# A change to a kernel

A Trainium2 kernel in Tile. Each change is traced through the code before it is run; then its result is given, and at the end why.

## The inputs

From the reference program:

~~~python
D_MODEL = 2048
BATCH = 1
SEQ = 256
DEPTH = 1
DEEPNORM_ALPHA = (2.0 * DEPTH) ** 0.25
DEEPNORM_BETA = (8.0 * DEPTH) ** -0.25
LN_EPS = 1e-5
RMS_EPS = 1e-6
ROPE_THETA = 10000.0
NEG_INF = -1e30
Q_BLOCK = 128
D_FF = 5632
FFN_RES_WEIGHT = 0.5
MLA_HEADS = 8
MLA_Q_RANK = 512
MLA_KV_RANK = 256
MLA_NOPE_DIM = 128
MLA_ROPE_DIM = 64
MLA_V_DIM = 128
NSA_HEADS = 8
NSA_KV_HEADS = 2
NSA_HEAD_DIM = 128
NSA_GROUP = NSA_HEADS // NSA_KV_HEADS
CMP_BLOCK = 32
CMP_STRIDE = 16
CMP_HIDDEN = 256
SEL_BLOCK = 64
SEL_TOPK = 16
WINDOW = 512
N_BRANCH = 3
FORCE_BONUS = 1e4
MIX_WIDTH = MLA_HEADS * MLA_V_DIM + NSA_HEADS * NSA_HEAD_DIM
NSA_KV_WIDTH = NSA_KV_HEADS * NSA_HEAD_DIM
IN_SIZES = (MLA_Q_RANK, MLA_KV_RANK, MLA_ROPE_DIM, NSA_HEADS * NSA_HEAD_DIM,
            NSA_KV_WIDTH, NSA_KV_WIDTH, NSA_KV_WIDTH, NSA_KV_WIDTH, NSA_KV_WIDTH, NSA_KV_WIDTH,
            N_BRANCH * NSA_HEADS)
IN_COLS = sum(IN_SIZES)
kernel_name = "hybrid_mla_nsa_macaron_deepnorm"
~~~

The reference program's inputs, by name, type and shape:

~~~text
x: float32 [1, 256, 2048]
ffn1_w_gate: float32 [1, 2048, 5632]
ffn1_w_up: float32 [1, 2048, 5632]
ffn1_w_down: float32 [1, 5632, 2048]
ln1_g: float32 [1, 2048]
ln1_b: float32 [1, 2048]
w_in: float32 [1, 2048, 3416]
mla_q_norm_g: float32 [1, 512]
mla_w_uq: float32 [1, 512, 1536]
mla_kv_norm_g: float32 [1, 256]
mla_w_ukv: float32 [1, 256, 2048]
nsa_gate_b: float32 [1, 24]
nsa_cmp_pe_k: float32 [1, 32, 128]
nsa_cmp_w1_k: float32 [1, 4096, 256]
nsa_cmp_w2_k: float32 [1, 256, 128]
nsa_cmp_pe_v: float32 [1, 32, 128]
nsa_cmp_w1_v: float32 [1, 4096, 256]
nsa_cmp_w2_v: float32 [1, 256, 128]
w_out: float32 [1, 2048, 2048]
ln2_g: float32 [1, 2048]
ln2_b: float32 [1, 2048]
ffn2_w_gate: float32 [1, 2048, 5632]
ffn2_w_up: float32 [1, 2048, 5632]
ffn2_w_down: float32 [1, 5632, 2048]
ln3_g: float32 [1, 2048]
ln3_b: float32 [1, 2048]
~~~

## The kernel

This version passes the check below. Parts that the changes do not touch are left out, as marked.

~~~python
import math
from contextlib import ExitStack
import numpy as np
import concourse.bass as bass
import concourse.tile as tile
from concourse import mybir
from concourse._compat import with_exitstack
from concourse.masks import make_identity
F32 = mybir.dt.float32
F32R = mybir.dt.float32r
AF = mybir.ActivationFunctionType
OP = mybir.AluOpType
AX = mybir.AxisListType
PSUM = bass.MemoryType.PSUM
P = 128
D = 2048
S = 256
NT = S // P
FF = 5632
KD = D // P
NCH = 512
ALPHA = 2.0 ** 0.25
LN_EPS = 1e-5
RMS_EPS = 1e-6
NEG = -1e30
HD = 128
QR, KVR, RD = 512, 256, 64
NCMP = 15
CB, CS = 32, 16
O_CKV, O_KR, O_Q, O_KC, O_KS, O_KW, O_G = 512, 768, 832, 1856, 2368, 2880, 3392
KT = 2
HEAD, SPARE = 8, 2
NM = 8
NW = 9
GATE, GATE7 = (0, 1, 2, 3, 4, 5, 6, 7), (2, 4, 5)
UP, UP7 = (0, 1, 3, 2, 4, 6, 5, 7), (1, 2, 4, 5)
LATE = (0, 3, 1, 6, 2, 4, 5, 7)
DOWN, DOWN7 = (4, 0, 1, 5, 2, 3, 6, 7), (0, 1, 2, 3)
FIRST = ("kn", "km", "lm", "ln")
DFF, DLAST, DTR, DEV, DLN, DSM = 4, 2, 7, 2, 4, 4
@with_exitstack
def layer(ctx: ExitStack, tc: tile.TileContext, a: dict, out: bass.AP):
    nc = tc.nc
    PE, V, A, G = nc.tensor, nc.vector, nc.scalar, nc.gpsimd
    const = ctx.enter_context(tc.tile_pool(name="const", bufs=1))
    rawp = ctx.enter_context(tc.tile_pool(name="rawp", bufs=5))
    sump = ctx.enter_context(tc.tile_pool(name="sump", bufs=3))
    hip = ctx.enter_context(tc.tile_pool(name="hip", bufs=6))
    lop = ctx.enter_context(tc.tile_pool(name="lop", bufs=6))
    tp = ctx.enter_context(tc.tile_pool(name="tp", bufs=16))
    work = ctx.enter_context(tc.tile_pool(name="work", bufs=2))
    att = ctx.enter_context(tc.tile_pool(name="att", bufs=1))
    stat = ctx.enter_context(tc.tile_pool(name="stat", bufs=3))
    bank = ctx.enter_context(tc.tile_pool(name="bank", bufs=8, space=PSUM))
    f = lambda t: t.bitcast(F32)
    W = {n: (a.get(n), (k // P) // KT, w) for n, (k, w) in _CHUNKS.items()}
    W2 = {n: (a[n + "_2"], (FF if "down" in n else D) // P // KT) for n in _PAIRED}
    def am(dt=F32):
        return att.tile([P, 8, P], dt, name="m", bufs=NM)
    def am2(dt=F32):
        m = am(dt)
        return m[:, 0:4, :], m[:, 4:8, :]
    def wk(shape):
        w = work.tile([P, NCH], F32, name="w", bufs=NW)
        if len(shape) == 3:
            return w[:, :shape[1] * shape[2]].rearrange("p (a b) -> p a b", a=shape[1])
        return w
    def bcast(src, n):
        return bass.AP(tensor=src.tensor, offset=src.offset, ap=[[0, P], [1, n]])
    def split(hi, lo, src):
        A.copy(hi, src)
        V.tensor_tensor(lo, src, f(hi), op=OP.subtract)
    def mm3(ps, x, wh, wl, first, last):
        xh, xl = x
        PE.matmul(ps, xh, wh, start=first, stop=False)
        PE.matmul(ps, xh, wl, start=False, stop=False)
        PE.matmul(ps, xl, wh, start=False, stop=last)
    lanes, now, flags, held = {}, [0], {}, [False]
    def until(*names):
        while any(n not in flags or flags[n] > now[0] for n in names):
            yield 1
    def flag(*name):
        flags[name] = now[0] + DEV
    def spawn(gen, lane=None):
        lanes.setdefault(lane if lane is not None else object(), []).append([now[0], gen])
    def steps():
        for q in list(lanes):
            while lanes[q] and lanes[q][0][0] <= now[0]:
                d = next(lanes[q][0][1], None)
                if d is not None:
                    lanes[q][0][0] = now[0] + d
                else:
                    lanes[q].pop(0)
                    if lanes[q]:
                        lanes[q][0][0] = now[0]
            if not lanes[q]:
                del lanes[q]
    def tick(n):
        for _ in range(n):
            now[0] += 1
            steps()
    def drain(*which):
        while any(q in lanes for q in which) if which else lanes:
            tick(1)
    turn = [0]
    def new_raw():
        turn[0] += 1
        return (sump if turn[0] % 8 >= 5 else rawp).tile([P, KT, NCH], F32, name="sum" if turn[0] % 8 >= 5 else "raw")
    ahead = {}
    def load(w, c, pc, spare=False):
        if (id(w), c, pc[0]) in ahead:
            return ahead.pop((id(w), c, pc[0]))
        ap, pairs, n = w[:3]
        paired = len(w) > 3
        k0, kn = pc[0], len(pc)
        assert pc == list(range(k0, k0 + kn)) and k0 // KT == pc[-1] // KT
        r0 = (c * pairs + k0 // KT) * P
        raw = new_raw()
        order = list(range(kn))
        if paired:
            r0 = (c // 2 * pairs + k0 // KT) * P
            src = w[3][r0:r0 + P].rearrange("p (i j n) -> p i j n", i=2, j=2)[:, :, c % 2, :]
            if c % 2:
                order = order[::-1]
            if kn < KT:
                at = k0 % KT if c % 2 == 0 else 1 - k0 % KT
                src = src[:, at:at + 1]
            nc.sync.dma_start(raw[:, :kn, :n], src)
        else:
            nc.sync.dma_start(raw[:, :kn, :n], ap[r0:r0 + P].rearrange("p (k n) -> p k n", k=KT)[:, k0 % KT:k0 % KT + kn])
        if spare:
            out = []
            for j in range(kn):
                hi, lo = (m.rearrange("p a b -> p (a b)")[:, :n] for m in am2(F32R))
                split(hi, lo, raw[:, j, :n])
                out.append((hi, lo))
            return [out[j] for j in order]
        hi = hip.tile([P, KT, NCH], F32R, name="whi")
        lo = lop.tile([P, KT, NCH], F32R, name="wlo")
        split(hi[:, :kn, :n], lo[:, :kn, :n], raw[:, :kn, :n])
        return [(hi[:, j, :n], lo[:, j, :n]) for j in order]
    def new_bank():
        return bank.tile([P, NCH], F32, name="bank")
    def gemm(x, w, c, ks, finish, head=0, tail=0, spare=0, first=KT, each=None, nxt=None):
        n = w[2]
        ps = [new_bank()[:, :n] for _ in range(NT)]
        pcs, i = [], 0
        while i < len(ks):
            step = first if i < KT else KT
            pcs.append(ks[i:i + step])
            i += step
        def go(t, pc, wp):
            for k, (hi, lo) in zip(pc, wp):
                mm3(ps[t], x(k, t), hi, lo, k == ks[0], k == ks[-1])
        mid = [pcs[i:i + 1] for i in range(head, len(pcs) - tail)]
        at = 0
        for r in ([pcs[:head]] if head else []) + mid + ([pcs[len(pcs) - tail:]] if tail else []):
            end = r[-1] is pcs[-1]
            held = []
            for pc in r:
                held.append((pc, load(w, c, pc, at == 0 and len(held) < spare)))
                go(0, *held[-1])
                if len(r) > 1:
                    tick(1)
            if end:
                if nxt:
                    ahead[id(nxt[0]), nxt[1], nxt[2]] = load(nxt[0], nxt[1], [nxt[2] + j for j in range(KT)])
                finish(0, ps[0])
            for h in held:
                go(1, *h)
                if len(r) > 1:
                    tick(1)
            if end:
                finish(1, ps[1])
            if len(r) == 1:
                tick(2)
            if each:
                each(at)
            at += 1
    def gemm2(x, xs, kps, seven, w, cp, finish, each=None, head=0, pre=None):
        src, pairs = W2[w]
        B, todo = {}, []
        s_at = [n for n, i in enumerate(kps) if i in seven]
        for i in kps:
            k, l = 2 * i, 2 * i + 1
            if i in seven:
                todo.append((i, [("p1", (k, 0), "kn"), ((0, 1), 3, "lm"), ((0, 0), (l, 0), "ln"), ("p5", 0, "t1"),
                                 ("p7", 2, "t3"), ("p6", 1, "t2"), ((1, 0), (l, 1), "t4")]))
            else:
                ops = {"kn": (k, 0), "lm": (l, 1), "ln": (l, 0), "km": (k, 1)}
                todo.append((i, [((t, ops[name][1]), (ops[name][0], t), name)
                                 for name in (FIRST if pre and not todo else ops) for t in range(NT)]))
        first, last = {}, {}
        for i, ops in todo:
            for o, op in enumerate(ops):
                first.setdefault(op[0], (i, o))
                last[op[0]] = (i, o)
        rest, heads = {}, []
        def weights(at, i):
            rows = src[(cp * pairs + i) * P:(cp * pairs + i + 1) * P]
            new = (lambda: rawp.tile([P, KT, NCH], F32, name="raw")) if seven else new_raw
            a_, b_ = new(), new()
            wt = {}
            def new_parts():
                if head and at == 0:
                    return [am(F32R).rearrange("p (k a) b -> p k (a b)", k=KT) for _ in range(2)]
                return hip.tile([P, KT, NCH], F32R, name="whi"), lop.tile([P, KT, NCH], F32R, name="wlo")
            def parts(v, names):
                n = len(names)
                hi, lw = new_parts()
                split(hi[:, :n], lw[:, :n], v[:, :n])
                for j in range(n):
                    wt[names[j]] = (hi[:, j], lw[:, j])
# ... lines 214 to 229 left out
            if i in seven:
                t13, t24 = (sump.tile([P, KT, NCH], F32, name="sum") for _ in range(2))
# ... lines 232 to 238 left out
        def mul(i, o, b, xp, name, wt):
            if b not in B:
                B[b] = new_bank()
            xp = sl(xs[i], xp) if isinstance(xp, int) else x(*xp)
            mm3(B[b], xp, *wt[name], first[b] == (i, o), last[b] == (i, o))
        for at, (i, ops) in enumerate(todo):
# ... lines 245 to 247 left out
            if at < head:
# ... lines 249 to 253 left out
                heads.append((i, ops, wt))
                if at == head - 1:
                    for i, ops, wt in heads:
                        for o, (b, xp, name) in enumerate(ops):
# ... lines 258 to 262 left out
            for o, (b, xp, name) in enumerate(ops):
                mul(i, o, b, xp, name, wt)
                if o == 3:
                    tick(1)
            if s_at and at == s_at[-1]:
                p1, q, u, z = (wk([P, NCH]) for _ in range(4))
                A.copy(p1, B["p1"])
                V.tensor_tensor(q, B["p6"], p1, op=OP.add)
                V.tensor_tensor(u, B["p7"], q, op=OP.add)
                V.tensor_tensor(q, B["p5"], q, op=OP.subtract)
                V.tensor_tensor(z, B["p5"], u, op=OP.subtract)
                rest = {(0, 0): p1, (0, 1): q, (1, 0): u, (1, 1): z}
            held[0] = bool(s_at) and s_at[0] - 1 <= at <= s_at[-1]
            tick(1)
            if each:
                each(at)
        for b in [(t, j) for t in range(NT) for j in range(2)]:
            if rest:
                V.tensor_tensor(rest[b], B[b], rest[b], op=OP.add)
            finish(*b, rest.get(b, B[b]))
    def new_T():
        return (tp.tile([P, 4, P], F32R, name="thi"), tp.tile([P, 4, P], F32R, name="tlo"))
    def sl(pair, j):
        return pair[0][:, j, :], pair[1][:, j, :]
    ident = const.tile([P, P], F32, name="ident")
    make_identity(nc, ident)
    y = [const.tile([P, D], F32, name=f"y{t}") for t in range(NT)]
    xT = {(kc, t): None for kc in range(4) for t in range(NT)}
    def sums(v):
        x11, x12, x21, x22 = v
        s = wk([P, 4, P])
        V.tensor_tensor(s[:, 0], x21, x22, op=OP.subtract)
        V.tensor_tensor(s[:, 1], s[:, 0], x11, op=OP.subtract)
        V.tensor_tensor(s[:, 2], x11, x21, op=OP.subtract)
        V.tensor_tensor(s[:, 3], s[:, 1], x12, op=OP.add)
        return s
    def parts(s):
        hl = am2(F32R)
        split(*hl, s)
        return hl
    xs0 = {}
    def load_x(k, n=2):
        raw = new_raw()[:, 0, :].rearrange("p (k n) -> p k n", k=KT)
        nc.sync.dma_start(raw[:, :n, :], a["xT"][k // KT * P:(k // KT + 1) * P, k % KT * S:(k % KT + n) * S]
                          .rearrange("p (k n) -> p k n", n=S))
        for t in range(NT):
            if k % 4 == 0:
                xT[k // 4, t] = new_T()
            hi, lo = xT[k // 4, t]
            j = k % 4
            split(hi[:, j:j + n, :], lo[:, j:j + n, :], raw[:, :n, t * P:(t + 1) * P])
        if k // KT in UP7:
            xs0[k // KT] = parts(sums([raw[:, j, t * P:(t + 1) * P] for t in range(NT) for j in range(2)]))
    def load_consts():
        c = {}
        kept = sum(w for n, w in _PACK if n[:2] != "w2")
        pack = const.tile([P, kept], F32, name="pack")
        nc.sync.dma_start(pack, a["pack"][:, :kept])
        at = 0
# ... lines 322 to 326 left out
        c["gate_b"] = const.tile([P, 24], F32, name="gate_b")
        G.dma_start(c["gate_b"], bcast(a["nsa_gate_b"], 24))
        z = const.tile([P, S], F32, name="cmask")
# ... lines 330 to 333 left out
        one = const.tile([P, NT, NCMP], F32, name="vmask")
        G.memset(one, 1.0)
        zero = const.tile([P, NT, NCMP], F32, name="nmask")
# ... lines 337 to 341 left out
        mh = const.tile([P, 1], F32, name="mhalf")
        G.memset(mh, -0.5)
        c["mhalf"] = mh
        return c
    def ffn(name, x, xs, done, begin=None, after=None, late=()):
        wg, wu, wd = (W[name + n] + (W2[name + n][0],) for n in ("_w_gate", "_w_up", "_w_down"))
        groups = [[0, 1, 2, 3], [4, 5, 6, 7], [8, 9, 10]]
        late = list(late)
        hT, hS, hs, sg = {}, {}, {}, {}
        def trans(cs, ready, want=()):
            for c in cs:
                v, sums_too = [], c in want
# ... lines 354 to 371 left out
        def gate(c0):
            def fin(t, j, r):
                A.activation(r, r, AF.Silu)
                sg[c0 + j, t] = r
            if c0:
                gemm2(x, xs, GATE, GATE7, name + "_w_gate", c0 // 2, fin)
                return
            def first(t, j, ps):
                sg[j, t] = wk([P, NCH])
                A.activation(sg[j, t], ps, AF.Silu)
            def rest(at):
                if begin and at == 7:
                    cst.update(load_consts())
# ... lines 385 to 388 left out
        def up(c0):
            def fin(t, j, r):
                hs[c0 + j, t] = sg[c0 + j, t]
                V.tensor_tensor(hs[c0 + j, t], r, sg[c0 + j, t], op=OP.mult)
            gemm2(x, xs, LATE if c0 in (4, 8) else UP, UP7, name + "_w_up", c0 // 2, fin, each=after if c0 == 0 else None)
            spawn(trans((c0, c0 + 1), now[0] + DFF, (0, 1, 4, 5, 9)), "T")
        def last():
            def fin(t, j, r):
                if j == 0:
                    A.activation(r, r, AF.Silu)
# ... lines 399 to 402 left out
            spawn(trans((10,), now[0] + DLAST), "T")
        def down(gi):
            grp = groups[gi]
            ks = list(range(grp[0] * 4, (grp[-1] + 1) * 4))
            xh = lambda k, t: sl(hT[k // 4, t], k % 4)
            def fin(t, n, ps):
                yc = y[t][:, n * NCH:(n + 1) * NCH]
                if gi == 0:
# ... lines 411 to 430 left out
    def rstd_of(v, eps):
        r = stat.tile([P, 1], F32, name="rstd")
        V.tensor_scalar(r, v, eps, None, op0=OP.add)
        G.tensor_tensor(r, r, cst["mhalf"], op=OP.pow)
        return r
    def ln_stats(t, n):
        if n == 0:
            st[t] = stat.tile([P, 4, 6], F32, name=f"bn{t}", bufs=1)
        V.bn_stats(st[t][:, n, :], y[t][:, n * NCH:(n + 1) * NCH])
    def norm_T(src, gcol, bcol, dst, k0):
        pt = new_bank().rearrange("p (a b) -> p a b", a=4)
        nj = src.shape[1] // P
        for j in range(nj):
            PE.transpose(pt[:, j, :], src[:, j * P:(j + 1) * P], ident)
        v = wk([P, 4, P])
        for j in range(nj):
            k = k0 + j
            if bcol is None:
                V.tensor_scalar(v[:, j, :], pt[:, j, :], gcol[:, k:k + 1], None, op0=OP.mult)
            elif j % 2:
                A.activation(v[:, j, :], pt[:, j, :], AF.Identity, bias=bcol[:, k:k + 1], scale=gcol[:, k:k + 1])
            else:
                V.tensor_scalar(v[:, j, :], pt[:, j, :], gcol[:, k:k + 1], bcol[:, k:k + 1], op0=OP.mult, op1=OP.add)
        split(dst[0][:, :nj, :], dst[1][:, :nj, :], v[:, :nj, :])
        return v
    def ln_rows(t, eps):
        mv = stat.tile([P, 2], F32, name="mv")
        V.bn_aggr(mv, st[t].rearrange("p a b -> p (a b)"))
        return mv[:, 0:1], rstd_of(mv[:, 1:2], eps)
    def ln(t, name, eps, x, xs=None):
        yc = [y[t][:, n * NCH:(n + 1) * NCH] for n in range(4)]
        with tc.high_priority():
            mu, r = ln_rows(t, eps)
            mr = stat.tile([P, 1], F32, name="mr")
            V.scalar_tensor_tensor(mr, mu, -1.0, r, op0=OP.mult, op1=OP.mult)
            for n in range(4):
                if n % 2 == 0:
                    V.tensor_scalar(yc[n], yc[n], mu, r, op0=OP.subtract, op1=OP.mult)
                else:
                    A.activation(yc[n], yc[n], AF.Identity, bias=mr, scale=r)
        yield DLN
        for n in range(4):
            x[n, t] = new_T()
            v = norm_T(yc[n], cst[name + "_g"], cst[name + "_b"], x[n, t], 4 * n)
            for j in range(2):
                if xs is not None and 2 * n + j in UP7:
                    xs.setdefault(2 * n + j, []).extend(v[:, 2 * j + i, :] for i in range(2))
            yield 1
    def ln_res(name, n):
        g, b = wk([P, NCH]), wk([P, NCH])
        G.dma_start(g, bcast(a[name + "_g"][0, n * NCH:(n + 1) * NCH], NCH))
        G.dma_start(b, bcast(a[name + "_b"][0, n * NCH:(n + 1) * NCH], NCH))
        for t in range(NT):
            yc = y[t][:, n * NCH:(n + 1) * NCH]
            V.tensor_tensor(yc, yc, g, op=OP.mult)
            V.tensor_tensor(yc, yc, b, op=OP.add)
    def ln_out(t, eps, gb):
        mu, r = ln_rows(t, eps)
        for n in range(4):
            cs = slice(n * NCH, (n + 1) * NCH)
            yc = y[t][:, cs]
            V.scalar_tensor_tensor(yc, yc, mu, gb[n][0], op0=OP.subtract, op1=OP.mult)
            V.scalar_tensor_tensor(yc, yc, r, gb[n][1], op0=OP.mult, op1=OP.add)
            nc.sync.dma_start(out[t * P:(t + 1) * P, cs], yc)
    cst = {}
    def begin(i):
        load_x(max(1, 2 * i), 2 if i else 1)
    def load_y(i):
        t, n = i // 4, i % 4
        nc.sync.dma_start(y[t][:, n * NCH:(n + 1) * NCH], a["x"][t * P:(t + 1) * P, n * NCH:(n + 1) * NCH])
    w0, ps0 = wk([P, NCH]), new_bank()
    V.memset(w0, 0.0)
    for _ in range(2):
        PE.matmul(ps0, w0[:, :P], w0, start=True, stop=True)
    load_x(0, 1)
    x1 = {}
    def done1(t, n):
        ln_stats(t, n)
        if n == 3:
            spawn(ln(t, "ln1", 4 * LN_EPS, x1))
            steps()
    ffn("ffn1", lambda k, t: sl(xT[k // 4, t], k % 4), xs0, done1, begin=begin, after=load_y)
    w_in = W["w_in"]
    xin = lambda k, t: sl(x1[k // 4, t], k % 4)
    KALL = list(range(KD))
    def rope(dst, ps, cos, sin, h, d):
        hf = d // 2
        u = wk([P, 4, HD])
        uv = u.rearrange("p a b -> p (a b)")[:, :h * d].rearrange("p (h d) -> p h d", h=h)
        cb = cos[:, None, :].broadcast_to([P, h, d])
        sb = sin[:, None, :].broadcast_to([P, h, d])
        V.tensor_tensor(dst, ps, cb, op=OP.mult)
        V.tensor_tensor(uv[:, :, :hf], ps[:, :, hf:], sb[:, :, :hf], op=OP.mult)
        V.tensor_tensor(uv[:, :, hf:], ps[:, :, :hf], sb[:, :, hf:], op=OP.mult)
        V.tensor_tensor(dst, dst, uv, op=OP.add)
    def rms(ps, n):
        junk = wk([P, NCH])
        ss = stat.tile([P, 1], F32, name="ss")
        A.activation(junk[:, :n], ps, AF.Square, accum_out=ss)
        v = stat.tile([P, 1], F32, name="ms")
        V.tensor_scalar(v, ss, 1.0 / n, None, op0=OP.mult)
        r = rstd_of(v, RMS_EPS)
        o = wk([P, NCH])
        V.tensor_scalar(o[:, :n], ps, r, None, op0=OP.mult)
        return o[:, :n]
    cq, ckv = {}, {}
    krT = att.tile([P, 2, NT, P], F32, name="krT")
    gates = att.tile([P, NT, 24], F32, name="gates")
    def fin_a(t, ps):
        def go():
            o = rms(ps, QR)
            yield DTR
            cq[t] = new_T()
            norm_T(o, cst["mla_q_norm_g"], None, cq[t], 0)
        spawn(go())
        steps()
    def fin_b(t, ps):
        def go():
            o = rms(ps[:, :KVR], KVR)
            kr = wk([P, 2, P])
            V.memset(kr, 0.0)
            rope(kr[:, 0:1, :RD], ps[:, KVR:KVR + RD].rearrange("p (h d) -> p h d", h=1), cst["cos64"][:, t, :],
                 cst["sin64"][:, t, :], 1, RD)
            V.tensor_copy(kr[:, 1, RD:], kr[:, 0, :RD])
            z = stat.tile([P, 24], F32, name="gz")
            V.tensor_tensor(z, ps[:, KVR + RD:KVR + RD + 24], cst["gate_b"], op=OP.add)
            A.activation(z, z, AF.Exp, scale=-1.0)
            V.tensor_scalar(z, z, 1.0, None, op0=OP.add)
            V.reciprocal(gates[:, t, :], z)
            yield DTR
            ckv[t] = new_T()
            norm_T(o, cst["mla_kv_norm_g"], None, ckv[t], 0)
            pt = new_bank().rearrange("p (a b) -> p a b", a=4)
            for j in range(2):
                PE.transpose(pt[:, j, :], kr[:, j, :], ident)
            A.copy(krT[:, :, t, :], pt[:, 0:2, :])
        spawn(go())
        steps()
    uq, ukv = W["mla_w_uq"], W["mla_w_ukv"]
    gemm(xin, w_in, 0, KALL, fin_a, head=HEAD, spare=SPARE, nxt=(W["w_in_b"], 0, 0))
    gemm(xin, W["w_in_b"], 0, KALL, fin_b, nxt=(w_in, 3, 0))
    def flat(t, h):
        return t.rearrange("p a b -> p (a b)").rearrange("p (h s) -> p h s", h=h)
    kcT, vcT = (flat(m, 2) for m in am2())
    def fin_c(t, ps):
        def go():
            kt = wk([P, 4, HD])
            pv = ps.rearrange("p (h d) -> p h d", h=4)
            rope(kt[:, 0:2, :], pv[:, 0:2, :], cst["cos128"][:, t, :], cst["sin128"][:, t, :], 2, HD)
            A.copy(kt[:, 2:4, :], pv[:, 2:4, :])
            yield DTR
            pt = new_bank().rearrange("p (a b) -> p a b", a=4)
            for j in range(4):
                PE.transpose(pt[:, j, :], kt[:, j, :], ident)
            A.copy(kcT[:, :, t * P:(t + 1) * P], pt[:, 0:2, :])
            A.copy(vcT[:, :, t * P:(t + 1) * P], pt[:, 2:4, :])
            flag("c", t)
        spawn(go())
        steps()
    gemm(xin, w_in, 3, KALL, fin_c, nxt=(uq, 2, 0))
    mix = {}
    def softmax(s, K, valid, gate, nh):
        mx = stat.tile([P, 4], F32, name="mx")
        V.tensor_reduce(mx[:, :nh], s, axis=AX.X, op=OP.max, negate=True)
        sm = stat.tile([P, 4], F32, name="sm")
        for h in range(nh):
            if valid is None:
                A.activation(s[:, h, :], s[:, h, :], AF.Exp, bias=mx[:, h:h + 1], accum_out=sm[:, h:h + 1])
            else:
                A.activation(s[:, h, :], s[:, h, :], AF.Exp, bias=mx[:, h:h + 1])
        if valid is not None:
            V.tensor_tensor(s, s, valid[:, None, :].broadcast_to([P, nh, K]), op=OP.mult)
            V.tensor_reduce(sm[:, :nh], s, axis=AX.X, op=OP.add)
        rs = stat.tile([P, 4], F32, name="rs")
        V.tensor_scalar(rs[:, :nh], sm[:, :nh], 1e-30, None, op0=OP.max)
        V.reciprocal(rs[:, :nh], rs[:, :nh])
        if gate is not None:
            V.tensor_tensor(rs[:, :nh], rs[:, :nh], gate, op=OP.mult)
        if K > P:
            for h in range(nh):
                A.mul(s[:, h, :], s[:, h, :], rs[:, h:h + 1])
        else:
            V.tensor_tensor(s, s, rs[:, :nh, None].broadcast_to([P, nh, K]), op=OP.mult)
    def causal(ps, t, nh, scale, gate):
        K = (t + 1) * P
# ... lines 616 to 624 left out
        for b in range(t + 1):
            for h in range(nh):
                PE.transpose(pv[:, b, h, :], sv[:, h, b * P:(b + 1) * P], ident)
        pT = wk([P, NCH])
        A.copy(pT[:, :nh * K], pt[:, :nh * K])
        yield DEV
        return pT[:, :nh * K].rearrange("p (b h q) -> p b h q", b=t + 1, h=nh)
    MSC = float((HD + RD) ** -0.5)
    NSC = float(HD ** -0.5)
    qrT = []
    def fin_qr(t, ps):
        def go():
            qt = wk([P, NCH])
            qv = qt.rearrange("p (h d) -> p h d", d=RD)
            rope(qv, ps.rearrange("p (h d) -> p h d", d=RD), cst["cos64"][:, t, :], cst["sin64"][:, t, :], 8, RD)
            yield DTR
            pt = new_bank().rearrange("p (a b) -> p a b", a=4)
            for j in range(4):
                PE.transpose(pt[:, j, :], qt[:, j * P:(j + 1) * P], ident)
            A.copy(qrT[t], pt)
            flag("mr", t)
        spawn(go(), f"mlar{t}")
        steps()
    def mla_proj(g, nxt):
        qnT, knT, vm = (am2() for _ in range(3))
        knT = [k.rearrange("p (h t) q -> p h t q", h=2) for k in knT]
        def fin_q(t, ps):
            def go():
                qt = wk([P, 4, HD])
                A.copy(qt, ps.rearrange("p (h d) -> p h d", h=4))
                yield DTR
                pt = new_bank().rearrange("p (a b) -> p a b", a=4)
                for j in range(4):
                    PE.transpose(pt[:, j, :], qt[:, j, :], ident)
                A.copy(qnT[t], pt)
                flag("mq", g, t)
            spawn(go(), f"mla{g}q{t}")
            steps()
        def fin_kv(hp):
            def fin(t, ps):
                def go():
                    pv = ps.rearrange("p (h d) -> p h d", h=2)
                    kt = wk([P, 2, HD])
                    A.copy(kt, pv[:, :, 0:HD])
                    A.copy(vm[t][:, 2 * hp:2 * hp + 2, :], pv[:, :, HD:])
                    yield DTR
                    pt = new_bank().rearrange("p (a b) -> p a b", a=4)
                    for j in range(2):
                        PE.transpose(pt[:, j, :], kt[:, j, :], ident)
                    A.copy(knT[hp][:, :, t, :], pt[:, 0:2, :])
                    flag("mk", g, hp, t)
                spawn(go(), f"mla{g}k{hp}{t}")
                steps()
            return fin
        gemm(lambda k, t: sl(cq[t], k), uq, g, list(range(4)), fin_q, nxt=(ukv, 2 * g, 0))
        for hp in range(2):
            gemm(lambda k, t: sl(ckv[t], k), ukv, 2 * g + hp, list(range(2)), fin_kv(hp),
                 nxt=nxt if hp else (ukv, 2 * g + 1, 0))
        return g, qnT, knT, vm
    def mla_att(g, qnT, knT, vm):
        def unit(t, h0, nh):
            K = (t + 1) * P
            yield from until(("mr", t), ("mq", g, t))
            for hp in range(h0 // 2, (h0 + nh) // 2):
                yield from until(*[("mk", g, hp, b) for b in range(t + 1)])
            ps = new_bank()
            for h in range(nh):
                hh = h0 + h
                o = ps[:, h * K:(h + 1) * K]
                PE.matmul(o, qnT[t][:, hh, :], knT[hh // 2][:, hh % 2].rearrange("p t q -> p (t q)")[:, :K], start=True,
                          stop=False)
                PE.matmul(o, qrT[t][:, 2 * g + hh // 2, :], krT[:, hh % 2].rearrange("p t q -> p (t q)")[:, :K],
                          start=False, stop=True)
            pT = yield from causal(ps[:, :nh * K], t, nh, MSC, None)
            po = new_bank().rearrange("p (a b) -> p a b", a=4)
            for h in range(nh):
                for b in range(t + 1):
                    PE.matmul(po[:, h, :], vm[b][:, h0 + h, :], pT[:, b, h, :], start=b == 0, stop=b == t)
            if (g, t) not in mix:
                mix[g, t] = new_T()
            split(mix[g, t][0][:, h0:h0 + nh, :], mix[g, t][1][:, h0:h0 + nh, :], po[:, :nh, :])
        for i, (t, h0, nh) in enumerate(((1, 0, 2), (1, 2, 2), (0, 0, 4))):
            spawn(unit(t, h0, nh), "AB"[i % 2])
    kT, vv = {}, {}
    def new_kv(n):
        k, v = am2()
        kT[n] = flat(k, 2)
        vv[n] = [v[:, 2 * t:2 * t + 2, :] for t in range(NT)]
    def fin_kv2(n):
        def fin(t, ps):
            def go():
                pv = ps.rearrange("p (h d) -> p h d", h=4)
                kt = wk([P, 4, HD])
                rope(kt[:, 0:2, :], pv[:, 0:2, :], cst["cos128"][:, t, :], cst["sin128"][:, t, :], 2, HD)
                A.copy(vv[n][t], pv[:, 2:4, :])
                yield DTR
                pt = new_bank().rearrange("p (a b) -> p a b", a=4)
                for j in range(2):
                    PE.transpose(pt[:, j, :], kt[:, j, :], ident)
                A.copy(kT[n][:, :, t * P:(t + 1) * P], pt[:, 0:2, :])
                flag(n, t)
            spawn(go(), f"kv{n}{t}")
            steps()
        return fin
    qTs = {}
    def q_proj(g, nxt):
        def fin(t, ps):
            def go():
                qt = wk([P, 4, HD])
                rope(qt, ps.rearrange("p (h d) -> p h d", h=4), cst["cos128"][:, t, :], cst["sin128"][:, t, :], 4, HD)
                yield DTR
                pt = new_bank().rearrange("p (a b) -> p a b", a=4)
                for j in range(4):
                    PE.transpose(pt[:, j, :], qt[:, j, :], ident)
                if t == 0:
                    qTs[g, 0], qTs[g, 1] = am2()
                A.copy(qTs[g, t], pt)
                flag("q", g, t)
            spawn(go(), f"q{g}{t}")
            steps()
        gemm(xin, w_in, 1 + g, KALL, fin, nxt=nxt)
    kcmpT = att.tile([P, 2, 16], F32, name="kcmpT")
    vcmp = att.tile([16, 2, HD], F32, name="vcmp")
    def compress(src, n):
        yield from until(("c", 0), ("c", 1))
        blk = [wk([P, NCH]).rearrange("p (l h i) -> p l h i", l=CS, h=2) for _ in range(2)]
        sv = src.rearrange("p h (i l) -> p l h i", l=CS)
        for o in range(2):
            pe = cst["pe_" + n][:, o * CS:(o + 1) * CS]
            V.memset(blk[o][:, :, :, NCMP:], 0.0)
            for h in range(2):
                V.tensor_tensor(blk[o][:, :, h, :NCMP], sv[:, :, h, o:o + NCMP],
                                pe[:, :, None].broadcast_to([P, CS, NCMP]), op=OP.add)
        yield 2
        pa = new_bank()
        w1 = a["nsa_cmp_w1_" + n]
        for l0 in range(0, CB, 4):
            raw = rawp.tile([P, KT, NCH], F32, name="raw")
            rv = raw.rearrange("p k n -> p (k n)").rearrange("p (l n) -> p l n", l=4)
            nc.sync.dma_start(rv, w1[l0 // 4 * P:(l0 // 4 + 1) * P].rearrange("p (l n) -> p l n", l=4))
            for j in range(4):
                l = l0 + j
                PE.matmul(pa[32 * j:32 * j + 32, :256], blk[l // CS][:, l % CS].rearrange("p h i -> p (h i)"),
                          rv[:, j, :], start=l0 == 0, stop=l0 + 4 == CB, tile_position=(0, 32 * j))
            yield 2
        hs, w2 = wk([P, NCH]), wk([P, 2, P])
        nc.sync.dma_start(w2.rearrange("p m d -> p (m d)"), cst["w2_" + n])
        A.copy(hs[:, :256], pa[:, :256])
        yield 4
        pt = new_bank().rearrange("p (a b) -> p a b", a=4)
        for m in range(2):
            PE.transpose(pt[:, m, :], hs[:, m * P:(m + 1) * P], ident)
        hid = att.tile([P, 2, 32], F32, name="hid", bufs=1)
        x = stat.tile([P, 2, 32], F32, name="gx", bufs=2)
        u = stat.tile([P, 2, 32], F32, name="gu", bufs=2)
        V.tensor_reduce(x, pt[:, 0:2, :].rearrange("p m (j c) -> p m c j", j=4), axis=AX.X, op=OP.add)
        V.tensor_tensor(u, x, x, op=OP.mult)
        V.tensor_tensor(u, u, x, op=OP.mult)
        V.scalar_tensor_tensor(u, u, 0.044715, x, op0=OP.mult, op1=OP.add)
        A.activation(u, u, AF.Tanh, scale=math.sqrt(2.0 / math.pi))
        V.tensor_scalar(u, u, 1.0, 0.5, op0=OP.add, op1=OP.mult)
        V.tensor_tensor(hid, u, x, op=OP.mult)
        yield 4
        po = new_bank().rearrange("p (a b) -> p a b", a=4)
        if n == "k":
            for m in range(2):
                PE.matmul(po[:, 0, :32], w2[:, m, :], hid[:, m, :], start=m == 0, stop=m == 1)
            V.tensor_copy(kcmpT.rearrange("p h i -> p (h i)"), po[:, 0, :32])
            flag("kcmp")
        else:
            for h in range(2):
                for m in range(2):
                    PE.matmul(po[:16, h, :], hid[:, m, h * 16:(h + 1) * 16], w2[:, m, :], start=m == 0, stop=m == 1)
            V.tensor_copy(vcmp, po[:16, 0:2, :])
            flag("vcmp")
    def nsa_att(g):
        pcTs = {}
        def cmp(t):
            yield from until(("q", g, t), ("kcmp",))
            qT = qTs[g, t]
            ps = new_bank().rearrange("p (a b) -> p a b", a=4)
            for h in range(4):
                PE.matmul(ps[:, h, :NCMP], qT[:, h, :], kcmpT[:, g, :NCMP], start=True, stop=True)
            pc = work.tile([P, 4, NCMP], F32, name="pc")
            V.scalar_tensor_tensor(pc, ps[:, :, :NCMP], NSC,
                                   cst["neg"][:, t, :][:, None, :].broadcast_to([P, 4, NCMP]), op0=OP.mult, op1=OP.add)
            softmax(pc, NCMP, cst["valid"][:, t, :], gates[:, t, 4 * g:4 * g + 4], 4)
            yield DSM
            pt = new_bank().rearrange("p (a b) -> p a b", a=4)
            for h in range(4):
                PE.transpose(pt[:NCMP, h, :], pc[:, h, :], ident)
            pcTs[t] = wk([P, 4, P])[:NCMP]
            V.tensor_copy(pcTs[t], pt[:NCMP])
            flag("pc", g, t)
        def unit(t, h0, nh):
            K = (t + 1) * P
            yield from until(("q", g, t), *[("sel", b) for b in range(t + 1)])
            qT = qTs[g, t]
            for bi, n in ((1, "sel"), (2, "win")):
                yield from until(*[(n, b) for b in range(t + 1)])
                ps = new_bank()
                for h in range(nh):
                    PE.matmul(ps[:, h * K:(h + 1) * K], qT[:, h0 + h, :], kT[n][:, g, :K], start=True, stop=True)
                gc = gates[:, t, bi * 8 + 4 * g + h0:bi * 8 + 4 * g + h0 + nh]
                pT = yield from causal(ps[:, :nh * K], t, nh, NSC, gc)
                if bi == 1:
                    yield from until(("pc", g, t), ("vcmp",))
                    po = new_bank().rearrange("p (a b) -> p a b", a=4)
                    pov = po[:, :nh, :].rearrange("p h q -> p (h q)")
                    PE.matmul(pov, vcmp[:NCMP, g, :], pcTs[t][:, h0:h0 + nh, :].rearrange("p h q -> p (h q)"), start=True,
                              stop=False)
                for b in range(t + 1):
                    PE.matmul(pov, vv[n][b][:, g, :], pT[:, b].rearrange("p h q -> p (h q)"), start=False,
                              stop=bi == 2 and b == t)
            if (2 + g, t) not in mix:
                mix[2 + g, t] = new_T()
            split(mix[2 + g, t][0][:, h0:h0 + nh, :], mix[2 + g, t][1][:, h0:h0 + nh, :], po[:, :nh, :])
        spawn(cmp(0), "A")
        spawn(cmp(1), "B")
        for i, (t, h0, nh) in enumerate(((0, 0, 4), (1, 0, 2), (1, 2, 2))):
            spawn(unit(t, h0, nh), "AB"[(g + i) % 2])
    def mixer(k, t):
        return sl(mix[k // 4, t], k % 4)
    def out_fin(t, ps, n, first):
        cs = slice(n * NCH, (n + 1) * NCH)
        if first:
            V.scalar_tensor_tensor(y[t][:, cs], y[t][:, cs], ALPHA, ps, op0=OP.mult, op1=OP.add)
        else:
            V.tensor_tensor(y[t][:, cs], ps, y[t][:, cs], op=OP.add)
    def out_proj(ks, ns, first):
        for n in ns:
            gemm(mixer, W["w_out"], n, ks, lambda t, ps: out_fin(t, ps, n, first))
    x2, xs2 = {}, {}
    def out_last(ks, ns):
        held = {}
        for t in range(NT):
            for n in ns:
                ps = new_bank()
                if t == 0:
                    held[n] = [(ks[i:i + KT], load(W["w_out"], n, ks[i:i + KT])) for i in range(0, len(ks), KT)]
                for pc, wp in held[n]:
                    for k, (hi, lo) in zip(pc, wp):
                        mm3(ps, mixer(k, t), hi, lo, k == ks[0], k == ks[-1])
                    tick(1)
                out_fin(t, ps, n, False)
                ln_stats(t, n)
            spawn(ln(t, "ln2", LN_EPS, x2, xs2))
            steps()
    qrT += am2()
    gemm(lambda k, t: sl(cq[t], k), uq, 2, list(range(4)), fin_qr, nxt=(uq, 0, 0))
    mla_att(*mla_proj(0, (w_in, 4, 0)))
    spawn(compress(kcT, "k"), "C")
    spawn(compress(vcT, "v"), "C")
    new_kv("sel")
    gemm(xin, w_in, 4, KALL, fin_kv2("sel"), each=lambda i: ln_res("ln1", i // 2) if i % 2 else None,
         nxt=(w_in, 1, 0))
    q_proj(0, (uq, 1, 0))
    mla_att(*mla_proj(1, (w_in, 5, 0)))
    new_kv("win")
    gemm(xin, w_in, 5, KALL, fin_kv2("win"), nxt=(w_in, 2, 0))
    nsa_att(0)
    q_proj(1, (W["w_out"], 0, 0))
    nsa_att(1)
    out_proj(list(range(8)), range(4), True)
    out_proj(list(range(8, 12)), range(4), False)
    drain()
    for n in range(1):
        gemm(mixer, W["w_out"], n, list(range(12, 16)),
             lambda t, ps: (out_fin(t, ps, n, False), ln_stats(t, n)))
    out_last(list(range(12, 16)), (1, 2, 3))
    gb3 = []
    def done3(t, n):
        ln_stats(t, n)
        if n == 3:
            if t == 0:
                for m in range(4):
                    gt = rawp.tile([P, KT, NCH], F32, name="raw") if m < 3 else None
                    g, b = (gt[:, 0, :], gt[:, 1, :]) if m < 3 else (wk([P, NCH]), wk([P, NCH]))
                    nc.sync.dma_start(g, bcast(a["ln3_g"][0, m * NCH:(m + 1) * NCH], NCH))
                    nc.sync.dma_start(b, bcast(a["ln3_b"][0, m * NCH:(m + 1) * NCH], NCH))
                    gb3.append((g, b))
            ln_out(t, 4 * LN_EPS, gb3)
    def sum2(i):
        xs2[i] = parts(sums(xs2[i]))
    ffn("ffn2", lambda k, t: sl(x2[k // 4, t], k % 4), xs2, done3,
        late=[lambda i=i: sum2(i) for i in UP7] + [lambda n=n: ln_res("ln2", n) for n in range(4)])
    drain()
def _rope_tables(d):
    half = d // 2
    inv = np.float32(10000.0) ** (-np.arange(half, dtype=np.float32) * np.float32(2.0 / d))
    ang = np.arange(S, dtype=np.float32)[:, None] * inv.astype(np.float32)[None, :]
    c, s = np.cos(ang).astype(np.float32), np.sin(ang).astype(np.float32)
    return np.concatenate([c, c], 1), np.concatenate([-s, s], 1)
_PACK = (("cos128", 256), ("sin128", 256), ("cos64", 128), ("sin64", 128), ("ln1_g", 16), ("ln1_b", 16), ("ln2_g", 16),
         ("ln2_b", 16), ("mla_q_norm_g", 4), ("mla_kv_norm_g", 2), ("pe_k", 32), ("pe_v", 32), ("w2_k", 256), ("w2_v", 256))
_CHUNKS = {"w_in": (D, NCH), "w_in_b": (D, 344), "mla_w_uq": (QR, NCH), "mla_w_ukv": (KVR, NCH), "w_out": (D, NCH)}
for _n in ("ffn1", "ffn2"):
    _CHUNKS.update({f"{_n}_w_gate": (D, NCH), f"{_n}_w_up": (D, NCH), f"{_n}_w_down": (FF, NCH), f"{_n}_gu": (D, NCH)})
_PAIRED = {f"{_n}_{_s}": _m for _n in ("ffn1", "ffn2")
           for _s, _m in (("w_gate", 10), ("w_up", 10), ("w_down", 4), ("gu", 2))}
def kernel(**inputs):
    import concourse.bacc as bacc
    from concourse.bass_utils import run_bass_kernel_spmd
    arr = {k: np.ascontiguousarray(v) for k, v in inputs.items()}
    w = arr["w_in"]
    cols = {"w_in": [(0, O_CKV), (O_Q, O_G)], "w_in_b": [(O_CKV, O_Q), (O_G, O_G + 24)]}
    arr.update({n: np.concatenate([w[:, :, i:j] for i, j in c], 2) for n, c in cols.items()})
    uq = arr["mla_w_uq"].reshape(1, QR, 8, HD + RD)
    arr["mla_w_uq"] = np.concatenate([uq[..., :HD].reshape(1, QR, -1), uq[..., HD:].reshape(1, QR, -1)], 2)
    for n in ("ffn1", "ffn2"):
        arr[n + "_gu"] = np.concatenate([arr[f"{n}_w_{s}"][:, :, 10 * NCH:] for s in ("gate", "up")], 2)
    for n, (k, c) in _CHUNKS.items():
        v = arr[n][0].reshape(k // (KT * P), KT, P, -1, c)
        v = v.transpose(3, 0, 2, 1, 4)
        if n in _PAIRED:
            m = _PAIRED[n]
            u = v[:m].reshape(m // 2, 2, -1, P, KT, c).transpose(0, 2, 3, 4, 1, 5)
            u = np.stack([u[..., 0, 0, :], u[..., 1, 1, :], u[..., 1, 0, :], u[..., 0, 1, :]], 3)
            arr[n + "_2"] = np.ascontiguousarray(u).reshape(-1, 2 * KT * c)
            del arr[n]
        else:
            arr[n] = np.ascontiguousarray(v).reshape(-1, KT * c)
    for n in ("k", "v"):
        v = arr[f"nsa_cmp_w1_{n}"].reshape(CB // 4, 4, P, 256)
        arr[f"nsa_cmp_w1_{n}"] = np.ascontiguousarray(v.transpose(0, 2, 1, 3)).reshape(-1, 4 * 256)
    x = arr["x"][0]
    arr["x"] = x
    arr["xT"] = np.ascontiguousarray(x.T.reshape(-1, KT, P, S).transpose(0, 2, 1, 3)).reshape(-1, KT * S)
    tab = {n: v for d in (HD, RD) for n, v in zip((f"cos{d}", f"sin{d}"), _rope_tables(d))}
    def by_partition(n):
        if n[:2] == "pe":
            return arr.pop("nsa_cmp_" + n)[0].T
        v = tab[n] if n in tab else arr.pop("nsa_cmp_" + n)[0] if n[:2] == "w2" else arr[n].reshape(-1, 1)
        return v.reshape(-1, P, v.shape[1]).transpose(1, 0, 2).reshape(P, -1)
    arr["pack"] = np.ascontiguousarray(np.concatenate([by_partition(n) for n, _ in _PACK], 1))
    for n in ("mla_q_norm_g", "mla_kv_norm_g"):
        del arr[n]
    nc = bacc.Bacc("TRN2", target_bir_lowering=False, num_devices=1, dynamic_dma_scratch_size=2048)
    aps, maps = {}, {}
    for n, v in arr.items():
        maps[f"in_{n}"] = v
        aps[n] = nc.dram_tensor(f"in_{n}", v.shape, mybir.dt.from_np(v.dtype), kind="ExternalInput").ap()
    o = nc.dram_tensor("out_0", (S, D), F32, kind="ExternalOutput").ap()
    with tile.TileContext(nc) as tc:
        with tc.manual_schedule(engines={mybir.EngineType.PE, mybir.EngineType.SP}):
            layer(tc, aps, o)
    r = run_bass_kernel_spmd(nc, [maps], core_ids=[0])
    return r.results[0]["out_0"].reshape(1, S, D)
~~~

## The check

Each version is built for the chip and then run in the instruction-level simulator with its race detector on. The run must end, and the outputs must be finite and agree with the reference within bounds. A version can fail by a data race, a semaphore race, a deadlock, NaN or inf, wrong values, a read of memory that it has not written, or a refusal by the build. The simulator fills memory that was never written with NaN and refuses most reads of bytes that still belong to an earlier tile. Tile gives a tile its slot at its first write; tiles of one tag take their slots in the order in which the code first writes them, while other ready work may be reordered; a deadlock over slots is found when the kernel is built.

## Change 1, to the kernel above

~~~diff
--- before.py
+++ after.py
@@ -29,13 +29,14 @@
 CB, CS = 32, 16
 O_CKV, O_KR, O_Q, O_KC, O_KS, O_KW, O_G = 512, 768, 832, 1856, 2368, 2880, 3392
 KT = 2
-HEAD, SPARE = 8, 2
 NM = 8
 NW = 9
 GATE, GATE7 = (0, 1, 2, 3, 4, 5, 6, 7), (2, 4, 5)
 UP, UP7 = (0, 1, 3, 2, 4, 6, 5, 7), (1, 2, 4, 5)
 LATE = (0, 3, 1, 6, 2, 4, 5, 7)
 DOWN, DOWN7 = (4, 0, 1, 5, 2, 3, 6, 7), (0, 1, 2, 3)
+WIN, WIN7 = (0, 1, 2, 3, 4, 6, 5, 7), (4, 5)
+WOUT, WOUT7 = (0, 1, 3, 2), (1, 2)
 FIRST = ("kn", "km", "lm", "ln")
 DFF, DLAST, DTR, DEV, DLN, DSM = 4, 2, 7, 2, 4, 4
 @with_exitstack
@@ -54,7 +55,7 @@
     bank = ctx.enter_context(tc.tile_pool(name="bank", bufs=8, space=PSUM))
     f = lambda t: t.bitcast(F32)
     W = {n: (a.get(n), (k // P) // KT, w) for n, (k, w) in _CHUNKS.items()}
-    W2 = {n: (a[n + "_2"], (FF if "down" in n else D) // P // KT) for n in _PAIRED}
+    W2 = {n: (a[n + "_2"], _CHUNKS[n][0] // P // KT) for n in _PAIRED}
     def am(dt=F32):
         return att.tile([P, 8, P], dt, name="m", bufs=NM)
     def am2(dt=F32):
@@ -177,7 +178,7 @@
             if each:
                 each(at)
             at += 1
-    def gemm2(x, xs, kps, seven, w, cp, finish, each=None, head=0, pre=None):
+    def gemm2(x, xs, kps, seven, w, cp, finish, each=None, head=0, pre=None, nxt=None):
         src, pairs = W2[w]
         B, todo = {}, []
         s_at = [n for n, i in enumerate(kps) if i in seven]
@@ -276,6 +277,8 @@
             tick(1)
             if each:
                 each(at)
+        if nxt:
+            ahead[id(nxt[0]), nxt[1], nxt[2]] = load(nxt[0], nxt[1], [nxt[2] + j for j in range(KT)])
         for b in [(t, j) for t in range(NT) for j in range(2)]:
             if rest:
                 V.tensor_tensor(rest[b], B[b], rest[b], op=OP.add)
@@ -457,7 +460,7 @@
         mv = stat.tile([P, 2], F32, name="mv")
         V.bn_aggr(mv, st[t].rearrange("p a b -> p (a b)"))
         return mv[:, 0:1], rstd_of(mv[:, 1:2], eps)
-    def ln(t, name, eps, x, xs=None):
+    def ln(t, name, eps, x, xs, want, now_too):
         yc = [y[t][:, n * NCH:(n + 1) * NCH] for n in range(4)]
         with tc.high_priority():
             mu, r = ln_rows(t, eps)
@@ -473,8 +476,11 @@
             x[n, t] = new_T()
             v = norm_T(yc[n], cst[name + "_g"], cst[name + "_b"], x[n, t], 4 * n)
             for j in range(2):
-                if xs is not None and 2 * n + j in UP7:
-                    xs.setdefault(2 * n + j, []).extend(v[:, 2 * j + i, :] for i in range(2))
+                if 2 * n + j in want:
+                    u = xs.setdefault(2 * n + j, [])
+                    u.extend(v[:, 2 * j + i, :] for i in range(2))
+                    if now_too and len(u) == 4:
+                        xs[2 * n + j] = parts(sums(u))
             yield 1
     def ln_res(name, n):
         g, b = wk([P, NCH]), wk([P, NCH])
@@ -503,11 +509,11 @@
     for _ in range(2):
         PE.matmul(ps0, w0[:, :P], w0, start=True, stop=True)
     load_x(0, 1)
-    x1 = {}
+    x1, xs1 = {}, {}
     def done1(t, n):
         ln_stats(t, n)
         if n == 3:
-            spawn(ln(t, "ln1", 4 * LN_EPS, x1))
+            spawn(ln(t, "ln1", 4 * LN_EPS, x1, xs1, WIN7, True))
             steps()
     ffn("ffn1", lambda k, t: sl(xT[k // 4, t], k % 4), xs0, done1, begin=begin, after=load_y)
     w_in = W["w_in"]
@@ -567,8 +573,6 @@
         spawn(go())
         steps()
     uq, ukv = W["mla_w_uq"], W["mla_w_ukv"]
-    gemm(xin, w_in, 0, KALL, fin_a, head=HEAD, spare=SPARE, nxt=(W["w_in_b"], 0, 0))
-    gemm(xin, W["w_in_b"], 0, KALL, fin_b, nxt=(w_in, 3, 0))
     def flat(t, h):
         return t.rearrange("p a b -> p (a b)").rearrange("p (h s) -> p h s", h=h)
     kcT, vcT = (flat(m, 2) for m in am2())
@@ -587,7 +591,9 @@
             flag("c", t)
         spawn(go())
         steps()
-    gemm(xin, w_in, 3, KALL, fin_c, nxt=(uq, 2, 0))
+    gemm2(xin, xs1, WIN, WIN7, "w_in_a", 0, lambda t, j, r: (fin_c if j else fin_a)(t, r), head=4,
+          nxt=(W["w_in_b"], 0, 0))
+    gemm(xin, W["w_in_b"], 0, KALL, fin_b, nxt=(w_in, 2, 0))
     mix = {}
     def softmax(s, K, valid, gate, nh):
         mx = stat.tile([P, 4], F32, name="mx")
@@ -742,7 +748,7 @@
                 flag("q", g, t)
             spawn(go(), f"q{g}{t}")
             steps()
-        gemm(xin, w_in, 1 + g, KALL, fin, nxt=nxt)
+        gemm(xin, w_in, g, KALL, fin, nxt=nxt)
     kcmpT = att.tile([P, 2, 16], F32, name="kcmpT")
     vcmp = att.tile([16, 2, HD], F32, name="vcmp")
     def compress(src, n):
@@ -851,47 +857,58 @@
             V.scalar_tensor_tensor(y[t][:, cs], y[t][:, cs], ALPHA, ps, op0=OP.mult, op1=OP.add)
         else:
             V.tensor_tensor(y[t][:, cs], ps, y[t][:, cs], op=OP.add)
-    def out_proj(ks, ns, first):
-        for n in ns:
-            gemm(mixer, W["w_out"], n, ks, lambda t, ps: out_fin(t, ps, n, first))
-    x2, xs2 = {}, {}
-    def out_last(ks, ns):
+    x2, xs2, xs3 = {}, {}, {}
+    late_mix = lambda k, t: mixer(k + 8, t)
+    def mix_sums(i):
+        v = []
+        for t in range(NT):
+            hi, lo = mix[2 + i // KT, t]
+            u = wk([P, 2, P])
+            js = slice(i % KT * KT, (i % KT + 1) * KT)
+            V.tensor_tensor(u, f(hi[:, js, :]), f(lo[:, js, :]), op=OP.add)
+            v += [u[:, j] for j in range(KT)]
+        xs3[i] = parts(sums(v))
+    def out_last(w, ks):
         held = {}
         for t in range(NT):
-            for n in ns:
+            for n in range(2):
                 ps = new_bank()
                 if t == 0:
-                    held[n] = [(ks[i:i + KT], load(W["w_out"], n, ks[i:i + KT])) for i in range(0, len(ks), KT)]
+                    held[n] = [(ks[i:i + KT], load(w, n, ks[i:i + KT])) for i in range(0, len(ks), KT)]
                 for pc, wp in held[n]:
                     for k, (hi, lo) in zip(pc, wp):
-                        mm3(ps, mixer(k, t), hi, lo, k == ks[0], k == ks[-1])
+                        mm3(ps, late_mix(k, t), hi, lo, k == ks[0], k == ks[-1])
                     tick(1)
-                out_fin(t, ps, n, False)
-                ln_stats(t, n)
-            spawn(ln(t, "ln2", LN_EPS, x2, xs2))
+                out_fin(t, ps, 2 + n, False)
+                ln_stats(t, 2 + n)
+            spawn(ln(t, "ln2", LN_EPS, x2, xs2, UP7, False))
             steps()
     qrT += am2()
-    gemm(lambda k, t: sl(cq[t], k), uq, 2, list(range(4)), fin_qr, nxt=(uq, 0, 0))
-    mla_att(*mla_proj(0, (w_in, 4, 0)))
     spawn(compress(kcT, "k"), "C")
     spawn(compress(vcT, "v"), "C")
     new_kv("sel")
-    gemm(xin, w_in, 4, KALL, fin_kv2("sel"), each=lambda i: ln_res("ln1", i // 2) if i % 2 else None,
-         nxt=(w_in, 1, 0))
+    gemm(xin, w_in, 2, KALL, fin_kv2("sel"), each=lambda i: ln_res("ln1", i // 2) if i % 2 else None, nxt=(uq, 2, 0))
+    gemm(lambda k, t: sl(cq[t], k), uq, 2, list(range(4)), fin_qr, nxt=(uq, 0, 0))
+    mla_att(*mla_proj(0, (w_in, 0, 0)))
     q_proj(0, (uq, 1, 0))
-    mla_att(*mla_proj(1, (w_in, 5, 0)))
+    mla_att(*mla_proj(1, (w_in, 3, 0)))
     new_kv("win")
-    gemm(xin, w_in, 5, KALL, fin_kv2("win"), nxt=(w_in, 2, 0))
+    gemm(xin, w_in, 3, KALL, fin_kv2("win"), nxt=(w_in, 1, 0))
     nsa_att(0)
     q_proj(1, (W["w_out"], 0, 0))
     nsa_att(1)
-    out_proj(list(range(8)), range(4), True)
-    out_proj(list(range(8, 12)), range(4), False)
-    drain()
-    for n in range(1):
-        gemm(mixer, W["w_out"], n, list(range(12, 16)),
-             lambda t, ps: (out_fin(t, ps, n, False), ln_stats(t, n)))
-    out_last(list(range(12, 16)), (1, 2, 3))
+    for n in range(4):
+        gemm(mixer, W["w_out"], n, list(range(8)), lambda t, ps: out_fin(t, ps, n, True),
+             each=lambda i: mix_sums(1) if n == 3 and i == 2 else None)
+    def mixed(at):
+        if at == 0:
+            drain()
+            mix_sums(2)
+    def fin_o(t, n, r):
+        out_fin(t, r, n, False)
+        ln_stats(t, n)
+    gemm2(late_mix, xs3, WOUT, WOUT7, "w_out_a", 0, fin_o, each=mixed)
+    out_last(W["w_out_b"], list(range(8)))
     gb3 = []
     def done3(t, n):
         ln_stats(t, n)
@@ -917,18 +934,23 @@
     return np.concatenate([c, c], 1), np.concatenate([-s, s], 1)
 _PACK = (("cos128", 256), ("sin128", 256), ("cos64", 128), ("sin64", 128), ("ln1_g", 16), ("ln1_b", 16), ("ln2_g", 16),
          ("ln2_b", 16), ("mla_q_norm_g", 4), ("mla_kv_norm_g", 2), ("pe_k", 32), ("pe_v", 32), ("w2_k", 256), ("w2_v", 256))
-_CHUNKS = {"w_in": (D, NCH), "w_in_b": (D, 344), "mla_w_uq": (QR, NCH), "mla_w_ukv": (KVR, NCH), "w_out": (D, NCH)}
+_CHUNKS = {"w_in": (D, NCH), "w_in_b": (D, 344), "mla_w_uq": (QR, NCH), "mla_w_ukv": (KVR, NCH), "w_out": (D // 2, NCH),
+           "w_in_a": (D, NCH), "w_out_a": (D // 2, NCH), "w_out_b": (D // 2, NCH)}
 for _n in ("ffn1", "ffn2"):
     _CHUNKS.update({f"{_n}_w_gate": (D, NCH), f"{_n}_w_up": (D, NCH), f"{_n}_w_down": (FF, NCH), f"{_n}_gu": (D, NCH)})
 _PAIRED = {f"{_n}_{_s}": _m for _n in ("ffn1", "ffn2")
-           for _s, _m in (("w_gate", 10), ("w_up", 10), ("w_down", 4), ("gu", 2))}
+           for _s, _m in (("w_gate", 10), ("w_up", 10), ("w_down", 4), ("gu", 2))} | {"w_in_a": 2, "w_out_a": 2}
 def kernel(**inputs):
     import concourse.bacc as bacc
     from concourse.bass_utils import run_bass_kernel_spmd
     arr = {k: np.ascontiguousarray(v) for k, v in inputs.items()}
     w = arr["w_in"]
-    cols = {"w_in": [(0, O_CKV), (O_Q, O_G)], "w_in_b": [(O_CKV, O_Q), (O_G, O_G + 24)]}
+    cols = {"w_in": [(O_Q, O_KC), (O_KS, O_G)], "w_in_a": [(0, O_CKV), (O_KC, O_KS)],
+            "w_in_b": [(O_CKV, O_Q), (O_G, O_G + 24)]}
     arr.update({n: np.concatenate([w[:, :, i:j] for i, j in c], 2) for n, c in cols.items()})
+    w = arr["w_out"]
+    h = D // 2
+    arr.update({"w_out": w[:, :h], "w_out_a": w[:, h:, :h], "w_out_b": w[:, h:, h:]})
     uq = arr["mla_w_uq"].reshape(1, QR, 8, HD + RD)
     arr["mla_w_uq"] = np.concatenate([uq[..., :HD].reshape(1, QR, -1), uq[..., HD:].reshape(1, QR, -1)], 2)
     for n in ("ffn1", "ffn2"):
~~~

### Trace

1. The diff, hunk by hunk:
   - Constants: HEAD and SPARE go; WIN, WIN7, WOUT and WOUT7 come.
   - `W2`: the pair count comes from `_CHUNKS`.
   - `gemm2`: gains `nxt`, a prefetch into raw, whi and wlo before the finish loop.
   - `ln`: gains `want` and `now_too`; it may call `parts(sums(u))`, with one w tile and one m tile.
   - `done1`: fills xs1 for pairs 4 and 5.
   - w_in: chunk 0 (cq) and the kc/vc chunk merge into one `gemm2` with head=4. The q, sel and win chunks become 0, 1, 2 and 3.
   - Order: compress and the sel gemm move ahead of mla_proj(0).
   - w_out: split into the top rows (4 chunks), w_out_a (paired) and w_out_b (2 chunks). `mix_sums`, `mixed` and `fin_o` are new, and `out_last(w, ks)` is rewritten.
   - Host: new column and row cuts, and two new `_PAIRED` names.

2. Do the host shapes match? w_in takes 832:1856 and 2368:3392, which is 2048 columns or 4 chunks: q0, q1, sel, win. The calls use g, 2 and 3, which match. w_in_a takes 0:512 and 1856:2368, so j=0 is cq and j=1 is kc/vc, as `(fin_c if j else fin_a)` expects. Its 2048 rows give 8 pairs, and m=2 gives reshape (1, 2, 8, ...). w_out is 1024 x 2048, or 4 row pairs and 4 chunks. w_out_a and w_out_b are each 1024 x 1024, or 4 row pairs and 2 chunks. `W2` gives 1024/128/2 = 4 for w_out_a. The old FF case is still 5632/256 = 22. The shapes agree.

3. Are the xs1 operands in the right order? `u.extend` for t=0 precedes t=1, since ln(0) is spawned first at the same pace. The list is therefore (t0,k), (t0,k+1), (t1,k), (t1,k+1), the order `load_x` gives to `sums`. `len(u) == 4` holds only in ln(1), at n=2. That replaces xs1[4] and xs1[5] by hi/lo pairs, which `sl(xs[i], xp)` reads first at trip 4. The ticks inside the head lines of `gemm2` are left out, so the exact tick of trip 4 is not claimed.

4. PSUM in that gemm2: four (t,j) banks plus p1, p5, p6 and p7 make 8 of 8. The p banks start at trip 4 and are read out after trip 6. ln(1) makes its last transpose 7 ticks after its spawn. Two passes over 4 head trips at one tick each would cover that, but those lines are omitted, so nothing rests on it here. The combinations such as `V.tensor_tensor(z, B["p5"], u...)` take one PSUM input each, which the Trainium skill's "PSUM — Partial Sum Buffer" page permits for VectorE.

5. Do w tiles run out at the finish? p1, q, u and z are 4. fin_a and fin_c take two each for each t, so 12 are first written against 9 slots. The tenth can use p1's slot after `rms` of (0,0) has read it. The eleventh and twelfth can use q's and u's slots, both read by code already issued. None of those readers needs a later tile, so this closes.

6. The head's split tiles: trip 0 uses m tiles, four of them if there are two parts of hi and lo. Trips 1, 2 and 3 would take two whi each, 6 of 6. The m total is about 4, plus 2 for xs1 and 1 for kcT, within NM=8.

7. The new order of m tiles: kcT, qrT, sel, three for mla 0, q0, three for mla 1, win, q1. mla_att(0) now has q_proj(0)'s 16 ticks and mla_proj(1)'s 8 before the win gemm. Its lanes are FIFO and its units come ahead of mla_att(1)'s. kcT's last read is near the start of the second compress, about 26 ticks in. No later unit that holds a slot precedes its own freeing reader in a way the printed lines show.

8. Does `mix_sums(1)` read finished rows? It runs at n=3, i=2, after 24 + 6 ticks, and 16 ticks of q_proj(1) precede that, so 46 ticks follow nsa_att(0). The old code first read mix[2] after 16 + 32 = 48. Lane A with two units of two causal passes each needs roughly 33, though causal is partly left out. i=1 takes mix[2], js 2:4, which is k=10 and 11. That equals late k=2 and 3. `mix_sums(2)` takes mix[3], js 0:2 (k=12, 13), after `drain()`. Both exist before trips 1 and 3 of WOUT.

9. Banks in `mixed`: B holds 4 after trip 0, and the two lanes may each hold a po, making 6. Two are left for ps and pt, which non-PE engines free. This holds.

10. `out_last(W["w_out_b"], list(range(8)))`: how many split tiles are alive? `held[n] = [(ks[i:i + KT], load(w, n, ks[i:i + KT])) for i in range(0, len(ks), KT)]` with 8 ks gives i = 0, 2, 4, 6, so 4 loads per n. `load` is called without `spare`, the tuple has three entries, and `ahead` holds no w_out_b key, so each load reaches `hi = hip.tile(... name="whi")` and `lo = lop.tile(... name="wlo")`. Both pools have bufs=6.
   - t=0, n=0: whi 1 to 4 are written and read.
   - t=0, n=1: whi 5 and 6 take the last slots; whi 7 and 8 are needed for k=4..7.
   - t=1, n=0 and n=1: `for pc, wp in held[n]` reads all eight again.

   The total is 8 against 6. The old call had 4 ks over three n: 2 x 3 = 6, exactly the pool.

11. Can a slot become free before whi 7? whi 1's last readers are the t=1, n=0 matmuls. PE keeps the written order under `tc.manual_schedule(engines={PE, SP})`, and the t=0, n=1 matmuls on whi 7 and 8 stand before them. So the A.copy of `split` into whi 7 waits for whi 1's release. That release waits for t=1 matmuls, which stand behind a matmul that needs whi 7. Reordering ACT or VectorE work does not break the cycle, because tiles of one tag get slots in order. wlo repeats the same count. Tiles from the preceding gemm2 only occupy slots further and cannot add any.

12. Is the hold real in bytes? `whi` and `wlo` each have one tag in their own pool, so no spare m slot is borrowed; for the weight splits only the `spare` branch or the gemm2 head uses am. The cycle stands on every schedule.

13. Weighing: the host cuts, chunk indices, sums order and finish tiles close on printed lines. The head ticks and causal yields stay partly unseen and suggest no definite fault. The eight held weight pairs in six slots are certain, and the builder would be expected to find them while allocating slots, before any simulation. The forecast is a deadlock over the whi/wlo slots in `out_last`.

Verdict before the run: it deadlocks (chance of passing: 3 in 100).

### Result

The version deadlocked.

~~~text
DeadlockException: Deadlock detected!
Tile whi_9427 (needed by I-9429, InstTensorCopy from kernel.py::72) is waiting for a slot of tag 'whi' (without tag= or offset=, a tile's tag is its name) of pool 'hip' (bufs=6); all of that tag's slots are held by whi_9364, whi_9370, whi_9376, whi_9382, whi_9415, whi_9421.
Tile sum_9711 (needed by I-9713, InstDMACopy from kernel.py::229) is waiting for a slot of tag 'sum' (without tag= or offset=, a tile's tag is its name) of pool 'sump' (bufs=3); all of that tag's slots are held by sum_9425, sum_9431, sum_9660.
If the tiles on a line above must be live at the same time, raise bufs= for their tag or give some of them another tag.
  line 990, in kernel: with tile.TileContext(nc) as tc:
~~~

## Trying a fix

Steps 10 and 11 found it: whi_9427 is the seventh of eight held tiles, its pool's six slots holding 9364 to 9421. sum_9711 waits behind sum_9425 and sum_9431, likely the unsplit stages. Two pairs need other room; `load` already offers m tiles through `spare`.

~~~diff
--- before.py
+++ after.py
@@ -875,5 +875,6 @@
                 ps = new_bank()
                 if t == 0:
-                    held[n] = [(ks[i:i + KT], load(w, n, ks[i:i + KT])) for i in range(0, len(ks), KT)]
+                    held[n] = [(ks[i:i + KT], load(w, n, ks[i:i + KT], n == 0 and i < 2 * KT))
+                               for i in range(0, len(ks), KT)]
                 for pc, wp in held[n]:
                     for k, (hi, lo) in zip(pc, wp):
~~~

Two of the eight loads move to m, two tiles each, so whi and wlo hold exactly 6 of 6. After `drain()` only the two xs3 tiles need m, giving at most 6 of 8, and their readers stand earlier on PE. The message names no earlier stall. The remaining risks are later m use in ffn2, partly left out, and wrong values that the deadlock hid; both seem modest. Chance of passing: 88 in 100.

The patched version passed the check.

The pass confirms that the shortage in `out_last` was the only fault the check meets; nothing was run on a chip. The patch cures the fault and keeps every part of the change. It takes four `m` tiles, held until the t=1 matmuls have read them. Whether a later use of `m` in ffn2 waits for them cannot be read off, because parts of `ffn` are left out. The printed code shows no second place to mend. That `sum_9711` was only a consequence agrees with the pass; the reading of its holders stays a likely one.

## Why change 1 failed

Tiles of one tag that are live at once need a slot each, as the message itself says. A wait for a slot never ends when the reads that would free it stand later, on an engine kept in written order, than a matmul that needs the waiting tile. Before the change, 4 ks over three n gave 2 x 3 = 6 pairs, exactly the pool.

On a chip. The build stops while the instructions are being ordered, so no program exists and nothing reaches a chip.

The trace in hindsight. The forecast was right. Steps 10 and 11 decided it, and they hold. The message confirms the `whi` count; the matching `lo` count was not reported. Step 7 gives the order of the `m` tiles wrongly as far as slots go: it lists qrT before sel, which is the order of the `am2()` calls. Slots follow first writes, and `fin_kv2("sel")` writes its tile at the end of the sel gemm, before `fin_qr` writes qrT. By the same rule `vm` of mla 0, which `fin_kv` writes at the first ukv finish, also precedes qrT, whose write comes after the `yield DTR` of `fin_qr`; in the same way `vm` of mla 1 precedes q0. The reported deadlock does not depend on this. The trace did not foresee the `sum` line.

Steps 3, 4 and 6 met the omitted head lines of `gemm2`, and step 8 rested on an estimate through the omitted `causal`. The patched version leaves the merged w_in `gemm2`, the `mix_sums` calls and the three `m` tiles of each `mla_proj` in place, so those doubts and step 7's concern over `m` slots close as far as the check goes. No second fault showed.

To carry over. When a loop that keeps loaded weight tiles for a second pass gets a longer contraction or other chunk counts, multiply loads per chunk by chunks held and compare with the tag's `bufs`, then check whether the freeing reads stand behind the waiting load's consumers on an engine kept in written order.
